# A change to a kernel

A Trainium2 kernel in Tile. Each change is traced through the code before it is run; then its result is given, and at the end why.

## The inputs

From the reference program:

~~~python
D_MODEL = 1024
BATCH = 1
SEQ = 256
DEPTH = 2
SSD_EXPAND = 2
SSD_INNER = SSD_EXPAND * D_MODEL
SSD_HEAD_DIM = 64
SSD_HEADS = SSD_INNER // SSD_HEAD_DIM
SSD_GROUPS = 4
SSD_STATE = 128
SSD_CONV = 5
SSD_CHUNK = 128
SSD_CONV_CH = SSD_INNER + 2 * SSD_GROUPS * SSD_STATE
DIFF_HEAD_DIM = 64
DIFF_HEADS = D_MODEL // (2 * DIFF_HEAD_DIM)
DIFF_WIDTH = DIFF_HEADS * 2 * DIFF_HEAD_DIM
Q_BLOCK = 128
ROPE_THETA = 10000.0
MEM_TOKENS = 256
CROSS_HEADS = 4
CROSS_HEAD_DIM = D_MODEL // CROSS_HEADS
CROSS_WIDTH = CROSS_HEADS * CROSS_HEAD_DIM
N_BRANCH = 3
IN_COLS = (SSD_INNER + SSD_CONV_CH + 2 * SSD_HEADS + 4 * DIFF_WIDTH
           + 2 * CROSS_WIDTH + N_BRANCH * D_MODEL)
DEEPNORM_ALPHA = (2 * DEPTH) ** 0.25
DEEPNORM_BETA = (8 * DEPTH) ** -0.25
NORM_EPS = 1e-5
N_META = 16
CONV_GROUPS = 8
CONV_GROUP_DIM = 64
D_CONV = CONV_GROUPS * CONV_GROUP_DIM
CONV_WIDTH = 3
MLA_HEADS = 8
QK_NOPE = 64
QK_ROPE = 32
V_HEAD = 64
Q_LORA = 256
KV_LORA = 128
NEG_INF = -1e30
def setup_inputs(seed=0):
    out = dict(first_inputs(seed))
    for name, value in second_inputs(seed + 1).items():
        if name != "x":
            out[name + "_2"] = value
    return out
def setup_inputs(seed=0):
    import zlib
    import numpy as np
    out = dict(_drawn_inputs(seed))
    spreads = {}
    factors = {'mem': 6.403,
     'conv_b': 8.0,
     'd_skip': 8.0,
     'ssd_norm_w': 8.0,
     'diff_lam': 8.0,
     'diff_norm_w': 8.0,
     'w_mem_kv': 6.037,
     'w_br_cross': 6.103,
     'gate_b': 8.0,
     'ln_g': 3.697,
     'ln_b': 3.611,
     'mix_b_gate_2': 8.0,
     'q_norm_g_2': 8.0,
     'kv_norm_g_2': 8.0}
    for name, (base, spread) in spreads.items():
        noise = np.random.default_rng([zlib.crc32(name.encode()), seed]).standard_normal(out[name].shape)
        drawn = base * np.exp(spread * noise) if base else spread * noise
        out[name] = __import__('jax').numpy.asarray(drawn.astype(out[name].dtype))
    for name, factor in factors.items():
        out[name] = (out[name] * factor).astype(out[name].dtype)
    return out
~~~

## The kernel

This version passes the check below. Parts that the changes do not touch are left out, as marked.

~~~python
import math
from contextlib import ExitStack
import numpy as np
import concourse.bass as bass
import concourse.tile as tile
from concourse import mybir
from concourse._compat import with_exitstack
F32 = mybir.dt.float32
R32 = mybir.dt.float32r
I32 = mybir.dt.int32
AF = mybir.ActivationFunctionType
ALU = mybir.AluOpType
AX = mybir.AxisListType
PSUM = bass.MemoryType.PSUM
DRAM = bass.MemoryType.DRAM
P = 128
WB, SB, AHEAD, NU = 3, 4, 300, 4
POOL = {"B": 2, "C": 2, "xs": 2, "z": 2, "chb": 3}
UPN, MID, NCHB = 4, 5, 4
S1 = 256
NM = 16
S2 = S1 + NM
SX = S2 + 2
KD = 8
DEPTH = 2
ALPHA = (2 * DEPTH) ** 0.25
EPS = 1e-5
RMS_EPS = 1e-6
OZ, OXS, OB, OC, ODT = 0, 2048, 4096, 4608, 5120
ODQ, ODK, ODV, ODG, OCQ, OCG, OGL = 5184, 6208, 7232, 8256, 9280, 10304, 11328
NF = 22
def plan_first(layer):
    out = []
    def cols(key, name, ranges, k0=0, k1=KD):
        out.append((key, [(name, layer, kt, ranges) for kt in range(k0, k1)]))
    def wide(key, name, c0, half):
        for q in range(4):
            cols((key, half, q), name, [(c0 + half * 512, 512)], 2 * q, 2 * q + 2)
# ... lines 39 to 78 left out
    def cols(key, name, ranges, k0=0, k1=KD):
        out.append((key, [(name, layer, kt, ranges) for kt in range(k0, k1)]))
    def ffn(n):
        for j in range(NF):
            cols(("up%d" % n, 0, j), "ffn%d_w_up_2" % n, [(j * P, P)])
            cols(("up%d" % n, 1, j), "ffn%d_w_up_2" % n, [((NF + j) * P, P)])
        for m in range(KD):
            for q, (a, b) in enumerate(((0, 8), (8, 16), (16, 22))):
                cols(("dn%d" % n, m, q), "ffn%d_w_down_2" % n, [(m * P, P)], a, b)
# ... lines 88 to 117 left out
PLANS = [plan_first(0), plan_first(1), plan_second(0), plan_second(1)]
def chunk_cols(chunk):
    return sum(n for _, _, _, ranges in chunk[1] for _, n in ranges)
def offsets(sizes):
    o, at = {}, 0
    for name, n in sizes:
        o[name] = at
        at += n
    o["_n"] = at
    return o
# ... lines 128 to 130 left out
CST = offsets([("ident", P), ("mL", P), ("mU", P), ("sA", P), ("sB", P), ("o512", P), ("o1024", P),
# ... lines 132 to 137 left out
    def put(name, a):
        dst, o = (c, CST) if name in CST else (c2, CST2)
        dst[:, o[name]:o[name] + a.shape[1]] = a
# ... lines 141 to 165 left out
class Slots:
    def __init__(self, pool, n, width, dtype, tag):
        self.dtype = dtype
        self.free_list = [pool.tile([P, width], dtype, tag=f"{tag}{i}", name=f"{tag}{i}") for i in range(n)]
    def get(self):
        return self.free_list.pop(0)
    def put(self, *ts):
        self.free_list.extend(ts)
class Pair:
    def __init__(self, h, l):
        self.h, self.l = h, l
def on_pool(key):
    if key[0] in ("up1", "up2"):
        return key[2] < UPN and key[1] == 1
    return key[-1] % POOL[key[0]] == 1 if key[0] in POOL else False
class Stream:
    def __init__(self, tc, pool, plan, drams):
        self.tc, self.nc, self.pool, self.drams = tc, tc.nc, pool, drams
        self.i = self.loaded = self.done = 0
        self.w, self.hl = {}, {}
        self.at = []
        for d, chunks in enumerate(plan):
            off = 0
            for key, segs in chunks:
                n = chunk_cols((key, segs))
                self.at.append((d, off, n, key))
                off += P * n
    def load(self):
        i = self.loaded
        d, off, n, _ = self.at[i]
        w = self.pool.tile([P, 1024], F32, tag="w", name=f"w{i}", bufs=WB)
        self.nc.sync.dma_start(w[:, :n], self.drams[d][off:off + P * n].rearrange("(p c) -> p c", c=n))
        self.w[i] = w
        self.loaded += 1
    def split(self):
        i = self.done
        while self.loaded <= i:
            self.load()
        n, key = self.at[i][2:]
        w = self.w.pop(i)
        h = self.pool.tile([P, 1024], R32, tag="wh", name=f"wh{i}", bufs=SB)
        l = self.pool.tile([P, 1024], R32, tag="wl", name=f"wl{i}", bufs=SB)
        self.nc.scalar.activation(h[:, :n], w[:, :n], AF.Copy)
        (self.nc.gpsimd if on_pool(key) else self.nc.vector).tensor_tensor(l[:, :n], w[:, :n], h[:, :n].bitcast(F32), op=ALU.subtract)
        self.hl[i] = Pair(h, l)
        self.done += 1
    def get(self, key):
        i = self.i
        assert self.at[i][3] == key, (self.at[i][3], key)
        n = len(self.at)
        with self.tc.high_priority(offset=AHEAD):
            while self.done < min(i + 2, n):
                self.split()
            while self.loaded < min(i + 4, n):
                self.load()
        self.i += 1
        return self.hl.pop(i)
@with_exitstack
def kernel_body(ctx: ExitStack, tc: tile.TileContext, x_t, mem_t, meta_t, pos, prm1, prm2, cst, cst2,
                           w0, w1, w2, w3, out):
    nc = tc.nc
    V, A, G, T = nc.vector, nc.scalar, nc.gpsimd, nc.tensor
    const = ctx.enter_context(tc.tile_pool(name="const", bufs=1))
    wpool = ctx.enter_context(tc.tile_pool(name="wpool", bufs=4))
    psum = ctx.enter_context(tc.tile_pool(name="psum", bufs=1, space=PSUM))
    dram = ctx.enter_context(tc.tile_pool(name="dram", bufs=2, space=DRAM))
    def bank(tag, bufs):
        return psum.tile([P, 512], F32, tag=tag, name=tag, bufs=bufs)
    def mm():
        return bank("mm", 4)
    def sc():
        return bank("sc", 2)
    def tr():
        return bank("tr", 1)
    def pv():
        return bank("pv", 1)
    cs = const.tile([P, CST["_n"]], F32, name="cs")
    p1 = [const.tile([P, P1["lam"]], F32, name=f"p1_{l}") for l in range(DEPTH)]
    p2 = []
    def C(name, n=P):
        return cs[:, CST[name]:CST[name] + n]
    ident = C("ident")
    def c1(l, name, i=0, n=1):
        return p1[l][:, P1[name] + i:P1[name] + i + n]
    def c2(l, name, i=0, n=1):
        return p2[l][:, P2[name] + i:P2[name] + i + n]
    eps = const.tile([P, 4], F32, name="eps")
    V.memset(eps[:, 0:1], EPS)
    V.memset(eps[:, 1:2], 4 * EPS)
    V.memset(eps[:, 2:3], RMS_EPS)
    st = Stream(tc, wpool, PLANS, [w0, w1, w2, w3])
    with tc.high_priority(offset=3 * AHEAD):
        st.load()
    XR = Slots(const, 16, SX, R32, "xr")
    XH = [XR.get() for _ in range(KD)]
    XL = [XR.get() for _ in range(KD)]
    XW = Slots(const, 16, SX, R32, "xw").free_list
    def split_to(h, l, src):
        A.activation(h, src, AF.Copy)
        V.tensor_tensor(l, src, h.bitcast(F32), op=ALU.subtract)
    def mm3(ps, items, start=True, stop=True):
        n = len(items)
        for i, (w, x) in enumerate(items):
            T.matmul(ps, w.h, x.h, start=start and i == 0, stop=False)
            T.matmul(ps, w.h, x.l, start=False, stop=False)
            T.matmul(ps, w.l, x.h, start=False, stop=stop and i == n - 1)
    def wsl(w, c, n=P):
        return Pair(w.h[:, c:c + n], w.l[:, c:c + n])
    evq = []
    sides = []
    def flush():
        while evq:
            evq.pop(0)()
    def tick():
        for s in list(sides):
            for _ in range(s[1]):
                try:
                    next(s[0])
                except StopIteration:
                    sides.remove(s)
                    break
    def finish():
        while sides:
            tick()
    def until(cond):
        while not cond():
            assert sides
            tick()
    def unit(keys, xs, width, evac, mid=None):
        ps = mm()
        nk = len(xs)
        k = 0
        for key in keys:
            w = st.get(key)
            n = min(8, nk - k)
            items = [(wsl(w, i * P), xs[k + i]) for i in range(n)]
            if mid is not None:
                mm3(ps[:, :width], items[:MID], stop=False)
                mid()
                items = items[MID:]
            mm3(ps[:, :width], items, start=k == 0 and mid is None, stop=k + n == nk)
            k += n
        flush()
        evq.append(lambda: evac(ps))
        tick()
# ... lines 311 to 324 left out
    class Norm:
        def __init__(self, slots, width, mul, eps_col, gb, X, c0=0, off=0):
            self.slots, self.width, self.mul, self.eps_col, self.gb = slots, width, mul, eps_col, gb
            self.off, self.to = off, slice(off, off + width)
            self.X, self.sl = X, slice(c0, c0 + width)
            self.own = [slots.get() for _ in range(KD + 8)]
            self.d = [t[:, :width] for t in self.own[:KD]]
            self.acc, self.sqa, self.dsum, self.cen, *self.sq = (t[:, :width] for t in self.own[KD:])
            self.cps = None
            for m in range(KD):
                G.tensor_tensor(self.d[m], X[m].h[:, self.sl].bitcast(F32), X[m].l[:, self.sl].bitcast(F32),
                                op=ALU.add)
        def centred(self, m):
            d, last = self.d, m == KD - 1
            s = self.sq[m % 4]
            E = V if last else G
            A.activation(s, d[m], AF.Square)
            if m == 0:
                self.first = s
            else:
                E.tensor_tensor(self.dsum, d[0] if m == 1 else self.dsum, d[m], op=ALU.add)
                E.tensor_tensor(self.sqa, self.first if m == 1 else self.sqa, s, op=ALU.add)
            if self.raw is not None:
                r = self.raw[m]
                g = self.gb(m)[:, 0:1]
                A.activation(r.h[:, self.to], d[m], AF.Copy, scale=g)
                V.scalar_tensor_tensor(r.l[:, self.to], d[m], g, r.h[:, self.to].bitcast(F32),
                                       op0=ALU.mult, op1=ALU.subtract)
            if m == KD - 2:
                A.activation(eps[:, 3:4], s[:, 0:1], AF.Sqrt)
        def evac(self, m, ps):
            d, p, cen = self.d, ps[:, :self.width], self.cen
            def shift(m):
                V.scalar_tensor_tensor(d[m], d[m], self.mul, cen, op0=ALU.mult, op1=ALU.subtract)
            if m < 2:
                V.scalar_tensor_tensor(d[m], d[m], self.mul, p, op0=ALU.mult, op1=ALU.add)
                if m == 1:
                    V.tensor_tensor(self.acc, d[0], d[1], op=ALU.add)
                return
            if m == 2:
                V.tensor_copy(cen, self.cps[:, :self.width])
                shift(2)
            V.tensor_tensor(d[m], d[m], p, op=ALU.add)
            if m == 2:
                for j in range(2):
                    V.tensor_tensor(d[j], d[j], cen, op=ALU.subtract)
                    self.centred(j)
            self.centred(m)
            if m < KD - 1:
                shift(m + 1)
        def run(self, keys_of, acts, raw):
            self.raw = raw
            w = self.width
            if raw is not None:
                c = slice(self.off + w, self.off + w + 2)
                for m in range(KD):
                    split_to(raw[m].h[:, c], raw[m].l[:, c], self.gb(m))
            for m in range(KD):
                unit(keys_of(m), acts, w, lambda ps, m=m: self.evac(m, ps))
                if m == 2:
                    self.cps = sc()
                    T.matmul(self.cps[:, :w], C("o256"), self.acc, start=True, stop=True)
            flush()
        def stats(self):
            w = self.width
            s1, s2 = sc(), sc()
            T.matmul(s1[:, :w], C("o1024"), self.dsum, start=True, stop=True)
            T.matmul(s2[:, :w], C("o1024"), self.sqa, start=True, stop=True)
            self.mean, self.rstd = self.acc, self.cen
            A.activation(self.dsum, s1[:, :w], AF.Square)
            V.tensor_copy(self.mean, s1[:, :w])
            V.tensor_tensor(self.rstd, s2[:, :w], self.dsum, op=ALU.subtract)
            A.activation(self.sqa, self.rstd, AF.Sqrt, bias=eps[:, self.eps_col:self.eps_col + 1])
            V.reciprocal(self.rstd, self.sqa)
        def fold(self, ps, c):
            n = self.off + self.width
            e = self.slots.get()
            V.scalar_tensor_tensor(e[:, self.to], self.mean, ps[:, n:n + 1], ps[:, self.to], op0=ALU.mult,
                                   op1=ALU.subtract, reverse1=True)
            V.tensor_copy(c, ps[:, n + 1:n + 2])
            if self.off:
                V.tensor_scalar(e[:, :self.off], ps[:, :self.off], c, None, op0=ALU.subtract)
            return e
        def normal(self, m, done, on_vector=False):
            d, gb = self.d[m], self.gb(m)
            (G if m >= 4 else V).tensor_tensor(d, d, self.mean, op=ALU.subtract)
            V.tensor_tensor(d, d, self.rstd, op=ALU.mult)
            if on_vector:
                V.tensor_scalar(d, d, gb[:, 0:1], gb[:, 1:2], op0=ALU.mult, op1=ALU.add)
            else:
                A.activation(d, d, AF.Identity, bias=gb[:, 1:2], scale=gb[:, 0:1])
            done(m, d)
        def close(self):
            self.slots.put(*self.own)
    with ExitStack() as b1:
        FP = b1.enter_context(tc.tile_pool(name="b1f", bufs=1))
        RS = Slots(FP, 16, S1, R32, "b1r")
        RS.put(*(t[:, :S1] for t in XW))
        FS = Slots(FP, 42, S1, F32, "b1s")
        tv = b1.enter_context(tc.tile_pool(name="b1v", bufs=1))
        cosT = FP.tile([P, S1], F32, name="cosT")
        sinT = FP.tile([P, S1], F32, name="sinT")
        nlam = FP.tile([P, DEPTH], F32, name="nlam")
        dnw = FP.tile([P, DEPTH], F32, name="dnw")
        tl = slice(NM, S2)
        def rope_tables(pool):
            ang, kk, rr = FS.get(), FS.get(), FS.get()
            pi = pool.tile([P, S1], I32, name="pi")
# ... lines 433 to 437 left out
            PH = float(np.float32(math.pi / 2))
            PL = math.pi / 2 - PH
            LIM = 3.1415925
# ... lines 441 to 453 left out
        def lambdas(l):
# ... lines 455 to 461 left out
            A.activation(ls[:, 0:2], ls[:, 0:2], AF.Exp)
            V.tensor_tensor(nlam[:, l:l + 1], ls[:, 1:2], ls[:, 0:1], op=ALU.subtract)
            V.tensor_scalar(nlam[:, l:l + 1], nlam[:, l:l + 1], -li, None, op0=ALU.add)
            V.tensor_scalar(dnw[:, l:l + 1], c1(l, "dnw"), 1.0 - li, None, op0=ALU.mult)
# ... lines 466 to 468 left out
        for l in range(DEPTH):
            y = [None] * 16
            BT, CT = [None] * 4, [None] * 4
            mk = []
            silu = [None]
            with ExitStack() as pa:
                ap = pa.enter_context(tc.tile_pool(name=f"pa{l}", bufs=1))
                dttok = ap.tile([P, 2, P], F32, name="dttok")
                nfc = ap.tile([P, 2, 64], F32, name="nfc")
                boff = ap.tile([P, 64], F32, name="boff")
                scr = dram.tile([64, S1], F32, tag="scr", name="scr")
                cbs, xtok = {}, {}
                ready = {"dt": False, "y": 0}
                def ev_dt(ps):
                    u, e, w_, t_ = (FS.get() for _ in range(4))
                    sg = ap.tile([P, 1], F32, name="sg")
# ... lines 485 to 492 left out
                    V.tensor_scalar(t_, w_, -1.0, None, op0=ALU.add)
                    V.tensor_tensor(e, e, t_, op=ALU.subtract)
                    V.reciprocal(t_, w_)
                    V.tensor_tensor(e, e, t_, op=ALU.mult)
# ... lines 497 to 502 left out
                def dt_gen():
# ... lines 504 to 520 left out
                    rows = ap.tile([64, S1], F32, name="rows")
# ... lines 522 to 533 left out
                def ev_conv(ps, ti, dst):
                    w_ = lambda k: c1(l, "cw", ti * 5 + k)
                    o = FS.get()
                    A.activation(o, ps[:, :S1], AF.Identity, bias=c1(l, "cb", ti), scale=w_(2))
                    for k, d in ((0, -2), (1, -1), (3, 1), (4, 2)):
                        a, b = max(0, -d), min(S1, S1 - d)
                        V.scalar_tensor_tensor(o[:, a:b], ps[:, a + d:b + d], w_(k), o[:, a:b],
                                               op0=ALU.mult, op1=ALU.add)
                    silu[0] = A.activation(dst, o, AF.Silu)
                    FS.put(o)
                def cb_gen():
                    for g in range(4):
# ... lines 546 to 548 left out
                        L = ap.tile([P, 2, P], F32, tag="cbL", name="cbL", bufs=2)
                        U = ap.tile([P, 2, P], F32, tag="cbU", name="cbU", bufs=2)
                        O = ap.tile([P, 2, P], F32, tag="cbO", name="cbO", bufs=2)
# ... lines 552 to 561 left out
                def xt_gen():
                    for g in range(4):
                        while ready["y"] < 4 * g - 4:
                            yield
                        xt = ap.tile([P, 2, 512], F32, tag="xt", name="xt", bufs=2)
                        for i in range(4):
# ... lines 568 to 571 left out
                            A.activation(xt[:, :, i * P:i * P + P],
                                         t[:, :S1].rearrange("p (a b) -> p a b", b=P), AF.Copy)
                            if i % 2:
                                yield
                        xtok[g] = xt
                def ssd_gen():
                    fbs = {}
                    last_silu = silu[0].ins
                    def fetch(j):
                        if j < 16:
                            f = ap.tile([P, 2, 2, S1], F32, tag="fb", name="fb", bufs=2)
                            nc.sync.dma_start(f, scr.rearrange("(d h) q -> d h q", d=2)[:, 2 * j:2 * j + 2, :]
                                              .partition_broadcast(P))
                            fbs[j] = f
                    Gs = {}
                    def products(j):
                        ps, gs = pv(), Gs.pop(j)
                        for i in range(2):
                            for s in range(2):
                                c0 = (j % 4) * P + 64 * i
                                T.matmul(ps[64 * i:64 * i + 64, :S1], xtok[j // 4][:, s, c0:c0 + 64], gs[i][:, s, :],
                                         start=s == 0, stop=s == 1)
                        V.scalar_tensor_tensor(y[j], y[j], c1(l, "dsk", j), ps[:, :S1], op0=ALU.mult, op1=ALU.add)
                        ready["y"] = j + 1
                    fetch(0)
                    fetch(1)
                    for j in range(16):
                        g = j // 4
                        while g not in cbs or g not in xtok:
                            yield
                        L, U, O = cbs[g]
                        fb = fbs.pop(j)
                        gs = []
                        for i in range(2):
                            h = 2 * j + i
                            ar = ap.tile([P, 2, P], F32, tag="ar", name="ar", bufs=2)
                            eo = ap.tile([P, 2, P], F32, tag="eo", name="eo", bufs=2)
                            W = ap.tile([P, 2, P], F32, tag="W", name="W", bufs=2)
                            gt = ap.tile([P, 2, S1], F32, tag="gt", name="gt", bufs=4)
                            for c in range(2):
                                A.activation(W[:, c, :], U[:, c, :], AF.Copy, scale=dttok[:, c, 32 + h:33 + h])
                            G.tensor_tensor(ar, fb[:, 0, i, :].rearrange("p (a b) -> p a b", b=P),
                                            nfc[:, :, h:h + 1].to_broadcast([P, 2, P]), op=ALU.add)
# ... lines 615 to 640 left out
                def ev_bc(ps, which, j):
                    t = FS.get()
                    ev_conv(ps, 16 + 4 * (which == "C") + j, t)
                    (BT if which == "B" else CT)[j] = t
                def ev_xs(ps, j):
                    t = FS.get()
                    ev_conv(ps, j, t)
                    y[j] = t
                mr = [Pair(RS.get(), RS.get()) for _ in range(KD)]
                mi = tv.tile([P, KD, S1], F32, tag="dv", name="mi")
                for a, b in ((0, 2), (2, 4), (4, 8)):
                    with tc.high_priority(offset=3 * AHEAD if l == 0 else 0):
                        nc.sync.dma_start(mi[:, a:b, :], mem_t[:, a:b, :])
                        for m in range(a, b):
                            split_to(mr[m].h, mr[m].l, mi[:, m, :])
                        if st.done == 0:
                            st.split()
                if l == 0:
                    xi = tv.tile([P, KD, S1], F32, tag="mv", name="xi")
                    nc.sync.dma_start(cs, cst)
                    nc.sync.dma_start(p1[0], prm1[0][:, :P1["lam"]])
                    for a, b in ((0, 4), (4, 8)):
                        nc.sync.dma_start(xi[:, a:b, :], x_t[:, a:b, :])
                    mt = ap.tile([P, KD, NM], F32, name="mt")
                    for m in range(KD):
                        split_to(X1[m].h, X1[m].l, xi[:, m, :])
                    rope_tables(ap)
                def ev_mk(ps):
                    t = FS.get()
                    with tc.high_priority(offset=AHEAD):
                        A.activation(t, ps[:, :S1], AF.Copy)
                    mk.append(t)
                for m in range(KD):
                    unit([("mk", m)], mr, S1, ev_mk)
                if l == 0:
                    nc.sync.dma_start(mt, meta_t)
                    nc.sync.dma_start(p1[1], prm1[1][:, :P1["lam"]])
                if norm is not None:
                    flush()
                    norm.close()
# ... lines 681 to 697 left out
                mv = tv.tile([P, KD, S1], F32, tag="mv", name="mv").rearrange("p (a b) c -> p a (b c)", a=2)
                def ev_mv(ps, half):
                    for t in range(2):
                        A.activation(mv[:, t, half * 512:half * 512 + 512], ps[t], AF.Copy)
                for half in range(2):
                    wide("mv", half, mr, lambda ps, half=half: ev_mv(ps, half))
# ... lines 704 to 707 left out
                def ev_cq(ps):
                    t = FS.get()
                    A.activation(t, ps[:, :S1], AF.Copy)
                    cq.append(t)
                for m in range(KD):
                    unit([("cq", m)], X1, S1, ev_cq)
                v = tv.tile([P, KD, S1], F32, tag="dv", name="v").rearrange("p (a b) c -> p a (b c)", a=2)
                def ev_dv(ps, half):
                    for t in range(2):
                        A.activation(v[:, t, half * 512:half * 512 + 512], ps[t], AF.Copy)
                for half in range(2):
                    wide("dv", half, X1, lambda ps, half=half: ev_dv(ps, half))
                flush()
                finish()
            with ExitStack() as pb:
                bp = pb.enter_context(tc.tile_pool(name=f"pb{l}", bufs=1))
                FX = Slots(bp, 10, S1, F32, f"b1x{l}_")
                extra = {id(t) for t in FX.free_list}
                FS.free_list = FS.free_list + FX.free_list
                oc = [None] * KD
                exps = [None]
                def softmax(ps, n, scale, tag):
                    v_ = ps[:, :n * S1].rearrange("p (a b) -> p a b", b=S1)
                    mx = bp.tile([P, 2], F32, tag="mx", name="mx", bufs=2)
                    ss = bp.tile([P, 2], F32, tag="ss", name="ss", bufs=2)
                    pm = bp.tile([P, n, S1], F32, tag=tag, name=tag, bufs=2)
                    V.reduce_max(mx[:, :n], v_, axis=AX.X)
                    V.tensor_scalar(mx[:, :n], mx[:, :n], -scale, None, op0=ALU.mult)
                    for c in range(n):
                        exps[0] = A.activation(pm[:, c, :], v_[:, c, :], AF.Exp, bias=mx[:, c:c + 1], scale=scale,
                                               accum_out=ss[:, c:c + 1])
                    V.reciprocal(ss[:, :n], ss[:, :n])
                    return pm, ss
                def turned(wt, wc, qt):
                    t = tr()
                    for kt in range(2):
                        T.transpose(t[:, kt * P:kt * P + P], wc[:, kt * P:kt * P + P], ident)
                    A.activation(wt[:, :, qt * P:qt * P + P], t[:, :S1].rearrange("p (a b) -> p a b", b=P), AF.Copy)
                def cross_gen():
                    turn, out_of = None, []
                    def weights(h):
                        for et in range(2):
                            ps = pv()
                            c0 = h * 256 + et * P
                            for kt in range(2):
                                T.matmul(ps[:, :S1], mv[:, kt, c0:c0 + P], wts[h][:, kt, :], start=kt == 0, stop=kt == 1)
                            o = FS.get()
                            V.tensor_copy(o, ps[:, :S1])
                            oc[2 * h + et] = o
                    wts = {}
                    for n in range(10):
                        h, qt = n // 2, n % 2
                        wc = None
                        if n < 8:
# ... lines 762 to 766 left out
                            wc = bp.tile([P, S1], F32, tag="wcc", name="wcc", bufs=2)
# ... lines 768 to 770 left out
                        if turn is not None:
                            g, q_, w_ = turn
                            if q_ == 0:
                                wts[g] = bp.tile([P, 2, S1], F32, tag="wtc", name="wtc", bufs=2)
                            turned(wts[g], w_, q_)
                            if q_ == 1:
                                FS.put(cq[2 * g], cq[2 * g + 1], mk[2 * g], mk[2 * g + 1])
                        turn = (h, qt, wc) if n < 8 else None
                        yield
                    weights(3)
                qs, ks, kl = [None] * KD, [None] * KD, [None] * KD
                HALF = (slice(0, 64), slice(64, 128))
                def ev_rope(ps, h, is_k):
                    t, sw = FS.get(), FS.get()
                    A.activation(t, ps[:, :S1], AF.Copy)
                    for i in range(4):
                        a, b = 32 * i, 32 * (i ^ 1)
# ... lines 788 to 790 left out
                    V.tensor_tensor(t, t, sw, op=ALU.add)
                    name = "ks" if is_k else "qs"
                    o = bp.tile([P, 2, S1], R32, tag=name, name=name, bufs=2)
                    low = bp.tile([P, 2, S1], R32, tag="kl", name="kl", bufs=2) if is_k else o
                    for c in range(2):
                        a, b = HALF[c], HALF[1 - c]
                        high = o[a, c, :]
                        A.activation(high, t[a, :], AF.Copy)
                        V.tensor_tensor(low[a if is_k else b, c, :], t[a, :], high.bitcast(F32), op=ALU.subtract)
                        if is_k:
                            A.activation(o[b, c, :], t[a, :], AF.Copy)
                            G.tensor_tensor(low[b, c, :], t[a, :], high.bitcast(F32), op=ALU.subtract)
                    if is_k:
                        ks[h], kl[h] = o, low
                    else:
                        qs[h] = o
                    FS.put(t, sw)
                od, vd = [None] * KD, [None] * KD
                def diff_gen():
                    turn, heads, squares = None, [], []
                    while ks[0] is None:
                        yield
                    for _ in range(2):
                        yield
                    for n in range(2 * KD + 3):
# ... lines 816 to 819 left out
                        if h < KD:
# ... lines 821 to 828 left out
                            wc = bp.tile([P, S1], F32, tag="wc", name="wc", bufs=2)
# ... lines 830 to 847 left out
                        if turn is not None:
                            g, q_, w_ = turn
                            if q_ == 0:
                                cur = bp.tile([P, 2, S1], F32, tag="wt", name="wt", bufs=2)
# ... lines 852 to 857 left out
                def diff_norm():
                    for h in range(KD):
                        V.reciprocal(vd[h], vd[h])
                        V.tensor_tensor(od[h], od[h], vd[h], op=ALU.mult)
                        FS.put(vd[h])
                        yield
                gate2 = [None] * KD
                def ev_graw(ps, m):
                    gate2[m] = FS.get()
                    A.activation(gate2[m], ps[:, :S1], AF.Identity, bias=c1(l, "gb", 2 * KD + m))
# ... lines 868 to 877 left out
                ysq = bp.tile([P, S1], F32, name="ysq")
                rst = bp.tile([P, S1], F32, name="rst")
                first = [None]
                def ev_silu(ps):
                    s = FS.get()
                    with tc.issue_after(last_act[0]):
                        silu[0] = A.activation(s, ps[:, :S1], AF.Silu)
                    return s
                def ev_z(ps, j):
                    s = ev_silu(ps)
                    V.tensor_tensor(y[j], y[j], s, op=ALU.mult)
                    A.activation(s, y[j], AF.Square)
                    if j == 0:
                        first[0] = s
                        return
                    G.tensor_tensor(ysq, first[0] if j == 1 else ysq, s, op=ALU.add)
                    FS.put(s)
                    if j == 1:
                        FS.put(first[0])
# ... lines 897 to 905 left out
                def ev_cg(ps, m):
                    s = ev_silu(ps)
                    V.tensor_tensor(s, s, oc[m], op=ALU.mult)
                    yc[m] = Pair(RS.get(), RS.get())
                    split_to(yc[m].h, yc[m].l, s)
                    FS.put(oc[m], s)
                def ev_dg(ps, m):
                    s = ev_silu(ps)
                    V.scalar_tensor_tensor(s, od[m], dnw[:, l:l + 1], s, op0=ALU.mult, op1=ALU.mult)
                    yd[m] = Pair(RS.get(), RS.get())
                    split_to(yd[m].h, yd[m].l, s)
                    FS.put(od[m], s)
# ... lines 918 to 928 left out
                def ev_gate(ps, i, m):
                    gate[0] = FS.get()
                    A.activation(gate[0], ps[:, :S1], AF.Sigmoid, bias=c1(l, "gb", i * KD + m))
                def ev_brc(ps, m):
                    acc[m] = gate2[m]
                    with tc.issue_after(silu[0].ins):
                        A.activation(acc[m], acc[m], AF.Sigmoid)
                    V.tensor_tensor(acc[m], acc[m], ps[:, :S1], op=ALU.mult)
                for m in range(KD):
                    unit([("brc", m)], yc, S1, lambda ps, m=m: ev_brc(ps, m))
# ... lines 939 to 941 left out
                def ev_brd(ps, m):
                    s = gate[0]
                    V.tensor_tensor(s, s, ps[:, :S1], op=ALU.mult)
                    G.tensor_tensor(acc[m], acc[m], s, op=ALU.add)
                    FS.put(s)
                for m in range(KD):
# ... lines 948 to 953 left out
                for j in range(16):
                    w_ = c1(l, "snw", j)
                    A.activation(yr[j].h, y[j], AF.Copy, scale=w_)
                    V.scalar_tensor_tensor(yr[j].l, y[j], w_, yr[j].h.bitcast(F32), op0=ALU.mult, op1=ALU.subtract)
                    FS.put(y[j])
                def ev_gate0(ps, m):
                    ev_gate(ps, 0, m)
                    V.tensor_tensor(gate[0], gate[0], rst, op=ALU.mult)
                def ev_brs(ps, m):
                    s = gate[0]
                    V.tensor_tensor(s, s, ps[:, :S1], op=ALU.mult)
                    V.tensor_tensor(acc[m], acc[m], s, op=ALU.add)
                    FS.put(s)
                for m in range(KD):
# ... lines 968 to 972 left out
                if l == DEPTH - 1:
                    mg = [Pair(XW[2 * m], XW[2 * m + 1]) for m in range(KD)]
                else:
                    mg = [Pair(RS.get(), RS.get()) for _ in range(KD)]
                for m in range(KD):
                    split_to(mg[m].h[:, :S1], mg[m].l[:, :S1], acc[m])
                    FS.put(acc[m])
                FS.free_list = [t for t in FS.free_list if id(t) not in extra]
                assert len(FS.free_list) == 42
# ... lines 982 to 988 left out
            for m in range(KD):
                norm.normal(m, lambda m, d: split_to(X1[m].h, X1[m].l, d))
    with ExitStack() as b2:
        FP = b2.enter_context(tc.tile_pool(name="b2f", bufs=1))
        RS = Slots(FP, 2 * NF - 16, SX, R32, "b2r")
        tp = b2.enter_context(tc.tile_pool(name="b2t", bufs=2))
        FS = Slots(FP, 44, S2, F32, "b2s")
        cs2 = FP.tile([P, CST2["_n"]], F32, name="cs2")
        G.dma_start(cs2, cst2)
        for l in range(DEPTH):
            t = FP.tile([P, P2["_n"]], F32, name=f"p2_{l}")
            G.dma_start(t, prm2[l])
            p2.append(t)
        def C2(name):
            return cs2[:, CST2[name]:CST2[name] + S2]
        kT = FP.tile([P, 8, S2], F32, name="kT")
        cols = FP.tile([P, 8], F32, name="cols")
        vtok = FP.tile([P, 3, 512], F32, name="vtok")
        ub = FP.tile([P, 2 + S2], F32, name="ub")
        V.memset(ub[:, 0:2], 0.0)
        X2 = [Pair(XH[m], XL[m]) for m in range(KD)]
        def body(pairs, width=S2, c0=0):
            return [Pair(p_.h[:, c0:c0 + width], p_.l[:, c0:c0 + width]) for p_ in pairs]
        def step(keys_of, acts, width, mul, eps_col, gb, users, c0=0, off=0):
            nonlocal X2
            old = X2
            n = Norm(FS, width, mul, eps_col, gb, old, c0, off)
            n.run(keys_of, body(acts, width), old if users else None)
            for p_ in acts:
                RS.put(p_.h, p_.l)
            if not users:
                n.stats()
                def final(m, d):
                    nc.sync.dma_start(out[:, m, :], d)
                for m in range(KD):
                    n.normal(m, final, m % 2 == 1)
                return
            X2 = [Pair(RS.get(), RS.get()) for _ in range(KD)]
            raw = body(old, off + width + 2)
            todo = []
            def early(ps, i, ev):
                e, c = n.fold(ps, cols[:, i:i + 1]), cols[:, i:i + 1]
                def rest():
                    G.tensor_tensor(e[:, n.to], e[:, n.to], n.rstd, op=ALU.mult)
                    ev(e, c)
                todo.append(rest)
            for i, (key, ev) in enumerate(users):
                unit([key], raw, off + width + 2, lambda ps, i=i, ev=ev: early(ps, i, ev), n.stats if i == 0 else None)
            flush()
            for m in range(KD):
                n.normal(m, lambda m, d: split_to(X2[m].h[:, n.to], X2[m].l[:, n.to], d))
                if off:
                    A.activation(X2[m].h[:, :off], old[m].h[:, :off].bitcast(F32), AF.Copy)
                    A.activation(X2[m].l[:, :off], old[m].l[:, :off].bitcast(F32), AF.Copy)
            for f_ in todo:
                f_()
# ... lines 1045 to 1047 left out
        class Ffn:
            def __init__(self, n, width=S2):
                self.u, self.d, self.w = "up%d" % n, "dn%d" % n, width
                self.h = [None] * NF
            def gate(self, src, j, bias=0.0):
                self.s = FS.get()
                A.activation(self.s[:, :self.w], src, AF.Silu, bias=bias)
            def up(self, src, j, bias=None):
                w = self.w
                s = self.s[:, :w]
                if bias is None:
                    V.tensor_tensor(s, s, src, op=ALU.mult)
                else:
                    V.scalar_tensor_tensor(s, src, bias, s, op0=ALU.add, op1=ALU.mult)
                self.h[j] = Pair(RS.get(), RS.get())
                split_to(self.h[j].h[:, :w], self.h[j].l[:, :w], s)
                FS.put(self.s)
            def users(self):
                def gate(j):
                    def ev(e, c):
                        self.gate(e[:, :self.w], j, c)
                        FS.put(e)
                    return ((self.u, 0, j), ev)
                def up(j):
                    def ev(e, c):
                        self.up(e[:, :self.w], j, c)
                        FS.put(e)
                    return ((self.u, 1, j), ev)
                return [f(j) for j in range(NU) for f in (gate, up)]
            def rest(self, j0):
                w = self.w
                x = body(X2, w)
                for j in range(j0, NF):
                    unit([(self.u, 0, j)], x, w, lambda ps, j=j: self.gate(ps[:, :w], j))
                    unit([(self.u, 1, j)], x, w, lambda ps, j=j: self.up(ps[:, :w], j))
                flush()
            def down(self, l, ln_i, users):
                step(lambda m: [(self.d, m, q) for q in range(3)], self.h, self.w, 2 * ALPHA, 1,
                     lambda m: c2(l, "lngb", 16 * ln_i + 2 * m, 2), users)
        class Mixer:
            def __init__(self, l):
                self.l, self.c0 = l, NM if l == DEPTH - 1 else 0
                self.lat, self.yv = {}, []
                self.units = [(j, i) for j in range(4) for i in range(3)]
            def latent(self, name, src, bias):
                t, q = FS.get(), FS.get()
                A.activation(t, src, AF.Identity, bias=bias)
                A.activation(q, src, AF.Square, bias=bias)
                self.lat[name] = (t, q)
            def users(self):
                def lat(key, name):
                    def ev(e, c):
                        self.latent(name, e[:, :S2], c)
                        FS.put(e)
                    return (key, ev)
                def kr(e, c):
                    a, b = slice(0, 64), slice(64, 128)
                    t, u = FS.get(), FS.get()
                    for p_, name in ((a, "kcos"), (b, "ksin")):
                        V.scalar_tensor_tensor(t[p_], e[p_, :S2], c[p_, 0:1], C2(name)[p_], op0=ALU.add, op1=ALU.mult)
                    A.activation(u[b], t[a], AF.Copy)
                    G.tensor_tensor(kT[b], t[b].unsqueeze(1).to_broadcast([64, 8, S2]),
                                    u[b].unsqueeze(1).to_broadcast([64, 8, S2]), op=ALU.add)
                    FS.put(e, t, u)
                def chb(j, i):
                    def ev(e, c):
                        self.chb(j, i, e[:, self.c0 if i == 2 else 0:S2], c)
                        FS.put(e)
                    return (("chb", j, i), ev)
                return [lat(("ckv",), "kv"), lat(("cq2", 0), "q0"), lat(("cq2", 1), "q1"), (("kr",), kr)] + [
                    chb(j, i) for j, i in self.units[:NCHB]]
            def chb(self, j, i, src, bias=0.0):
                if i == 0:
                    self.hold = FS.get()
                    A.activation(self.hold, src, AF.Identity, bias=bias)
                elif i == 1:
                    self.conv(j, src, bias)
                else:
                    o, w = self.hold[:, self.c0:], S2 - self.c0
                    V.scalar_tensor_tensor(o, src, bias, o, op0=ALU.add, op1=ALU.mult)
                    self.yv.append(Pair(RS.get(), RS.get()))
                    split_to(self.yv[j].h[:, :w], self.yv[j].l[:, :w], o)
                    FS.put(self.hold)
            def conv(self, j, src, bias=0.0):
                V.scalar_tensor_tensor(ub[:, 2:], src, bias, self.hold, op0=ALU.add, op1=ALU.mult)
                o, w = self.hold, lambda k: c2(self.l, "cw", 3 * j + k)
                A.activation(o, ub[:, 2:], AF.Copy, scale=w(2))
                for k in (1, 0):
                    V.scalar_tensor_tensor(o, ub[:, k:k + S2], w(k), o, op0=ALU.mult, op1=ALU.add)
# ... lines 1137 to 1154 left out
            def run(self, users):
                l, lat = self.l, self.lat
                c0, W = self.c0, S2 - self.c0
                X, XQ = body(X2), body(X2, W, c0)
# ... lines 1159 to 1190 left out
                pa = tp.tile([NM, 8, NM], F32, tag="pa", name="pa", bufs=1) if c0 == 0 else None
                def meta_gen():
# ... lines 1193 to 1195 left out
                    sa = tp.tile([NM, 8, NM], F32, tag="sa", name="sa", bufs=1)
                    ma = tp.tile([NM, 8], F32, tag="ma", name="ma", bufs=1)
# ... lines 1198 to 1211 left out
                def mla_gen():
# ... lines 1213 to 1215 left out
                    def scores(h):
                        pbs = []
                        for b, (q0, n, m0) in enumerate(((16, 144, 128), (144, 272, 0))):
                            ps = sc()
                            T.matmul(ps[:, :n], qT[h][:, q0:q0 + P], kT[:, h, 0:n], start=True, stop=True)
                            s = tp.tile([P, S2], F32, tag=f"s{b}", name=f"s{b}", bufs=2)
                            sm = tp.tile([P, 2], F32, tag="sm", name="sm", bufs=4)
# ... lines 1223 to 1232 left out
                    def turns(h, pbs):
                        sb, sc_ = pbs
                        p0 = tp.tile([NM, S2], F32, tag="p0", name="p0", bufs=2)
                        p1_ = tp.tile([P, 384], F32, tag="p1", name="p1", bufs=2)
# ... lines 1237 to 1248 left out
                    def values(h, p0, p1_, po):
                        i = h % 2
                        d = slice(64 * i, 64 * i + 64)
                        c = slice(h * 64, h * 64 + 64)
                        T.matmul(po[d, c0:S2], vtok[0:NM, 0, c], p0[:, c0:], start=True, stop=False)
                        T.matmul(po[d, 16:S2], vtok[:, 1, c], p1_[:, 0:256], start=False, stop=False)
                        T.matmul(po[d, 144:S2], vtok[:, 2, c], p1_[:, 256:384], start=False, stop=True)
                        if i == 1:
                            s = FS.get()
                            V.tensor_copy(s[:, :W], po[:, c0:S2])
                            split_to(ym[h // 2].h[:, :W], ym[h // 2].l[:, :W], s[:, :W])
                            FS.put(s)
# ... lines 1261 to 1275 left out
                def ev_gate(ps, i, m):
                    gate[m] = FS.get()
                    A.activation(gate[m][:, :W], ps[:, :W], AF.Sigmoid, bias=c2(l, "gb", i * KD + m))
                def ev_br(ps, i, m):
                    g = gate[m][:, :W]
                    V.tensor_tensor(g, g, ps[:, :W], op=ALU.mult)
                    if i == 0:
                        acc[m] = gate[m]
                    else:
                        V.tensor_tensor(acc[m][:, :W], acc[m][:, :W], g, op=ALU.add)
                        FS.put(gate[m])
# ... lines 1287 to 1324 left out
def pack(plan, arrays):
    parts = []
    for key, segs in plan:
        cols = [arrays[name][layer][kt * P:(kt + 1) * P, a:a + n] for name, layer, kt, ranges in segs for a, n in ranges]
        parts.append(np.concatenate(cols, axis=1).reshape(-1))
    return np.concatenate(parts)
def feature_tiles(a):
    t, d = a.shape
    return np.ascontiguousarray(a.T.reshape(d // P, P, t).transpose(1, 0, 2))
def columns(a):
    return a.reshape(-1, P).T
def between(g, b):
    return np.stack([columns(g), columns(b)], axis=2).reshape(P, -1)
def kernel(**inputs):
# ... lines 1339 to 1370 left out
    args = [nc.dram_tensor(k, v.shape, mybir.dt.from_np(v.dtype), kind="ExternalInput").ap()
            for k, v in arrays.items()]
    out = nc.dram_tensor("out_t", (P, KD, S1), F32, kind="ExternalOutput").ap()
# ... lines 1374 to 1379 left out
~~~

## The check

Each version is built for the chip and then run in the instruction-level simulator with its race detector on. The run must end, and the outputs must be finite and agree with the reference within bounds. A version can fail by a data race, a semaphore race, a deadlock, NaN or inf, wrong values, a read of memory that it has not written, or a refusal by the build. The simulator fills memory that was never written with NaN and refuses most reads of bytes that still belong to an earlier tile. Tile gives a tile its slot at its first write; tiles of one tag take their slots in the order in which the code first writes them, while other ready work may be reordered; a deadlock over slots is found when the kernel is built.

## Change 1, to the kernel above

~~~diff
--- before.py
+++ after.py
@@ -259,6 +259,8 @@
     XR = Slots(const, 16, SX, R32, "xr")
     XH = [XR.get() for _ in range(KD)]
     XL = [XR.get() for _ in range(KD)]
+    csum = const.tile([P, S2], R32, name="csum")
+    o256 = const.tile([P, P], R32, name="o256")
     XW = Slots(const, 16, SX, R32, "xw").free_list
     def split_to(h, l, src):
         A.activation(h, src, AF.Copy)
@@ -359,7 +361,7 @@
             if m < 2:
                 V.scalar_tensor_tensor(d[m], d[m], self.mul, p, op0=ALU.mult, op1=ALU.add)
                 if m == 1:
-                    V.tensor_tensor(self.acc, d[0], d[1], op=ALU.add)
+                    V.tensor_tensor(csum[:, :self.width], d[0], d[1], op=ALU.add)
                 return
             if m == 2:
                 V.tensor_copy(cen, self.cps[:, :self.width])
@@ -383,7 +385,7 @@
                 unit(keys_of(m), acts, w, lambda ps, m=m: self.evac(m, ps))
                 if m == 2:
                     self.cps = sc()
-                    T.matmul(self.cps[:, :w], C("o256"), self.acc, start=True, stop=True)
+                    T.matmul(self.cps[:, :w], o256, csum[:, :w], start=True, stop=True)
             flush()
         def stats(self):
             w = self.width
@@ -405,11 +407,11 @@
             if self.off:
                 V.tensor_scalar(e[:, :self.off], ps[:, :self.off], c, None, op0=ALU.subtract)
             return e
-        def normal(self, m, done, on_vector=False):
+        def normal(self, m, done, sub=None, mul=None, affine=None):
             d, gb = self.d[m], self.gb(m)
-            (G if m >= 4 else V).tensor_tensor(d, d, self.mean, op=ALU.subtract)
-            V.tensor_tensor(d, d, self.rstd, op=ALU.mult)
-            if on_vector:
+            (sub or (G if m >= 4 else V)).tensor_tensor(d, d, self.mean, op=ALU.subtract)
+            (mul or V).tensor_tensor(d, d, self.rstd, op=ALU.mult)
+            if affine is V:
                 V.tensor_scalar(d, d, gb[:, 0:1], gb[:, 1:2], op0=ALU.mult, op1=ALU.add)
             else:
                 A.activation(d, d, AF.Identity, bias=gb[:, 1:2], scale=gb[:, 0:1])
@@ -658,6 +660,7 @@
                 if l == 0:
                     xi = tv.tile([P, KD, S1], F32, tag="mv", name="xi")
                     nc.sync.dma_start(cs, cst)
+                    A.activation(o256, C("o256"), AF.Copy)
                     nc.sync.dma_start(p1[0], prm1[0][:, :P1["lam"]])
                     for a, b in ((0, 4), (4, 8)):
                         nc.sync.dma_start(xi[:, a:b, :], x_t[:, a:b, :])
@@ -721,7 +724,7 @@
                 finish()
             with ExitStack() as pb:
                 bp = pb.enter_context(tc.tile_pool(name=f"pb{l}", bufs=1))
-                FX = Slots(bp, 10, S1, F32, f"b1x{l}_")
+                FX = Slots(bp, 8, S1, F32, f"b1x{l}_")
                 extra = {id(t) for t in FX.free_list}
                 FS.free_list = FS.free_list + FX.free_list
                 oc = [None] * KD
@@ -1021,7 +1024,7 @@
                 def final(m, d):
                     nc.sync.dma_start(out[:, m, :], d)
                 for m in range(KD):
-                    n.normal(m, final, m % 2 == 1)
+                    n.normal(m, final, G if m >= 3 else V, V, V if m % 3 == 1 else A)
                 return
             X2 = [Pair(RS.get(), RS.get()) for _ in range(KD)]
             raw = body(old, off + width + 2)
~~~

### Trace

1. The diff, hunk by hunk.
 - Hunk 1: new const tiles `csum` [128, 272] R32 (1088 B per partition) and `o256` [128, 128] R32 (512 B).
 - Hunk 2: `Norm.evac` at m == 1 writes d[0]+d[1] into `csum[:, :self.width]` instead of `self.acc`.
 - Hunk 3: the centring matmul into the `sc()` bank takes `o256` and `csum[:, :w]`, both R32, instead of two F32 operands.
 - Hunk 4: `normal` takes engines `sub`, `mul` and `affine`.
 - Hunk 5: one ScalarE copy C("o256") → `o256`, after the `cs` DMA, at l == 0.
 - Hunk 6: the FX slots of phase pb go from 10 to 8.
 - Hunk 7: the final output normalisation passes explicit engines.

2. Who writes `o256` before its first read? `A.activation(o256, C("o256"), AF.Copy)` stands directly after `nc.sync.dma_start(cs, cst)`, so Tile sees the read of `cs` after its write and gives the copy a wait on the DMA. The first reader is the matmul in `Norm.run`, traced much later. The slice is CST["o256"] plus 128 columns, the very slice that the old matmul read, so the name exists in the constants. The branch runs only at l == 0, and `o256` sits in the const pool, whose bufs=1 tile nobody else writes. All 128×128 elements are written. There is no unwritten byte here.

3. Could this copy stop ScalarE in a cycle? ScalarE is strict FIFO by the Trainium skill's PSUM page, so the copy holds later activations until `cs` has landed. The `cs` DMA reads DRAM and writes a fresh const tile, so it has no data or slot wait of its own. Weight loads ahead of it on the sync queue may wait for a `w` slot (WB = 3). Such a slot is freed by the activation and subtract in `split`, which do not read `o256`. Tile places an instruction once what it depends on is placed, so a load already queued before `cs` waits on splits already placed, not on this copy. No cycle appears.

4. Is `csum` written before the matmul? Run the loop of `run`. At m = 0, `unit` queues evac(0). At m = 1, `unit` flushes evac(0), so d[0] is complete, and queues evac(1). At m = 2, `unit` issues its products, flushes evac(1), which writes d[1] and then `csum`, and queues evac(2). After that the `m == 2` branch takes `sc()` and issues the matmul. At m = 3 the flush runs evac(2), which copies `self.cps` to `cen`. Write, matmul and read stand in that order in the trace. m = 7 does not touch `csum`; the trailing `flush()` runs evac(7).

5. Widths: the first block uses 256, the second part 272 or 256 (`S1`, or a W of 272 − 16). `csum` has 272 columns, so every slice fits, and writer and reader use the same width in one Norm. The output has at most 272 fp32 columns, 1088 B, within one 2 KiB bank.

6. `csum` is now shared by all Norms where `acc` belonged to each. Could a later Norm overwrite it early? The later add is a VectorE write to a tile that an earlier TensorE matmul read; Tile tracks that and puts a semaphore between them. Inside a Norm there is one write and one read. The suspicion ends at tile tracking.

7. What became of `self.acc`? Its printed readers are the old matmul and `self.mean`, which aliases it. `stats` does `V.tensor_copy(self.mean, s1[:, :w])` before `fold` and `normal` read the mean. With the first write gone, the first write of that slot in this Norm is that copy, at full width. In `step`, `n.stats` comes as `mid` of the first user unit, before `flush()` reaches `early`, so `fold` sees a written mean. The part of `centred` that is printed never names `acc`.

8. Operand legality: `mm3` already multiplies R32 by R32 into F32 PSUM. `csum` is written directly in R32 by VectorE with F32 inputs, as `split_to` writes `l`; `o256` is written in R32 by ScalarE, as `h` is. Neither is a bitcast of unrounded F32 data. ScalarE and VectorE may write SBUF, and no PSUM operand is involved.

9. Do the values survive the rounding to R32? The result is `cen`, a per-token shift. It is subtracted from d[0] and d[1] at m == 2 and from each other d[m] by `shift`, so all eight tiles get the same stored shift. The mean and the square sum are taken from the shifted tiles, and layer norm removes any common shift. `cen` must only be near the mean to keep E[d²] − mean² well conditioned; a small relative error does not spoil that. The shift must be equal over partitions: the name and the two-tile sum point to a uniform 1/256, a power of two, though the line that fills it is left out. The path through `raw` and `fold` subtracts the mean of the same shifted d, so it is also invariant.

10. `normal`: callers without engines get `sub=None`, `mul=None`, `affine=None`, hence G for m ≥ 4 else V, then V, then ScalarE: the old behaviour. The final call gives, for m = 0: V, V, A; m = 1: V, V, V; m = 3: G, V, A; m = 4: G, V, V; m = 7: G, V, V. GpSimd gets F32 SBUF tiles only. `affine` A falls to the else branch, which is ScalarE. The three operations on d[m] run on different engines, but each depends on the last through the same tile, so Tile puts the waits. `final` DMAs the finished d, and each tile is its own slot.

11. FX from 10 to 8: is there a `FS.get()` on an empty list? FS has 42 + 8 = 50 in pb. Entering pb, y holds 16, mk 8, cq 8: 32 out, 18 free. cross_gen trades four of cq and mk for two of oc per head, ending at 16 + 8 = 24. diff_gen adds od and vd, at most 16: 40. gate2 adds 8: 48. `ev_z` adds at most two, the held `first[0]` and s: 50, if all vd were still out. `diff_norm` puts vd back by one per trip once it runs. Temporaries in cross_gen, diff_gen and the gate lines are left out, so the exact peak stays open. The closing `assert len(FS.free_list) == 42` filters FX by id and is independent of 8 or 10.

12. Space: pb loses 2048 B and gains 1600 B, net −448 B. Phase pa and block b2 gain 1600 B each. The tiles put pa near 207,000 B before the change, of about 212,992 B, but some of the constant widths are left out, so the exact total cannot be formed. The limit in pa is a residual risk.

13. Forecast. Every printed new access is ordered: the riskiest, the matmul reading `csum`, is closed by the flush in `unit` at m = 2 that traces the add first, and `o256` by the copy behind the `cs` DMA. No wrong value follows, because the shift cancels. What remains is a build refusal, from an empty FS list with two fewer slots or from SBUF space in pa; neither follows from the printed lines. A pass is expected.

Verdict before the run: it passes the check (chance of passing: 83 in 100).

### Result

The version passed the check.

## Why change 1 passed

A near version read memory that it had not written, or went out of bounds:

~~~text
RuntimeError: Attempt to read data for sbuf tensor cs_66 (id: 6) accessed memory that's uninitialized
~~~

From that version to this one:

~~~diff
--- before.py
+++ after.py
@@ -262,5 +262,4 @@
     csum = const.tile([P, S2], R32, name="csum")
     o256 = const.tile([P, P], R32, name="o256")
-    A.activation(o256, C("o256"), AF.Copy)
     XW = Slots(const, 16, SX, R32, "xw").free_list
     def split_to(h, l, src):
@@ -662,4 +661,5 @@
                     xi = tv.tile([P, KD, S1], F32, tag="mv", name="xi")
                     nc.sync.dma_start(cs, cst)
+                    A.activation(o256, C("o256"), AF.Copy)
                     nc.sync.dma_start(p1[0], prm1[0][:, :P1["lam"]])
                     for a, b in ((0, 4), (4, 8)):
~~~

The weak place is the first read of `cs`. `A.activation(o256, C("o256"), AF.Copy)` reads bytes that only `nc.sync.dma_start(cs, cst)` fills. Here the copy is traced on the line after that DMA, so Tile records a read after a write and gives ScalarE the wait.

In the near version the same copy stood right after the `o256` tile was made, ahead of the DMA in the code. Tile then has no earlier write for the read to wait on; the only order left puts the later DMA behind the read. The simulator stopped with "sbuf tensor cs_66 (id: 6) accessed memory that's uninitialized". The message names the tensor and not the reader; the copy is the reader, since its position is all that differs and every other read of `cs` is the same in the version that passed.

The deciding rule is that dependences follow the order in which the code writes accesses, which is how Tile tracks reads and writes; the message shows the broken case.

The other new operand holds too: at m = 2 `unit` flushes the evac that writes `csum[:, :self.width]` before the centring matmul is traced, and `shift` subtracts one shared `cen`, so rounding in it cancels in the norm.

On a chip. No chip run of this version is shown, and a pass in the simulator leaves that open.

The trace in hindsight. The forecast was right. Step 2 decided it, by noting that the copy into `o256` reads `cs` on the line after the DMA that writes it; the near version fails on that order. Step 4 closed the same question for `csum`. No step that bears on the result is false. One sentence of step 10 is too broad: the three operations on d[m] run on three different engines only for m = 3, 5 and 6, and by its own list all three are on VectorE for m = 1; the dependence through the same tile orders them either way.

Step 9 rested on an unseen line for the equal shift over partitions, and steps 11 and 12 on left-out temporaries and widths. The pass settles those doubts for this build: the shift does no harm within the bounds, 8 FX slots suffice, and the 1600 B of new const tiles fit.

To carry over. When a copy derived from a constant tile is added, check that it is traced after the DMA that fills that tile; Tile cannot order a read behind a write that the code issues later.
